# A change to a kernel

A Trainium2 kernel in raw Bass for eight cores. Each change is traced through the code before it is run; then its result is given, and at the end why.

## The inputs

From the reference program:

~~~python
D_MODEL = 1024
BATCH = 1
SEQ = 1024
DEPTH = 1
HEAD_DIM = 64
ATTN_WIDTH = D_MODEL // 2
CONV_WIDTH = D_MODEL - ATTN_WIDTH
N_Q_HEADS = ATTN_WIDTH // HEAD_DIM
N_KV_HEADS = 2
GQA_GROUP = N_Q_HEADS // N_KV_HEADS
KV_WIDTH = N_KV_HEADS * HEAD_DIM
WINDOW = 128
BLOCK = 128
ROT_DIM = HEAD_DIM // 4
ROPE_THETA = 500000.0
CONV_W = 3
D_FF = 2816
N_MOD = 9
LN_EPS = 1e-5
DN_ALPHA = (2.0 * DEPTH) ** 0.25
DN_BETA = (8.0 * DEPTH) ** -0.25
IN_WIDTH = ATTN_WIDTH + 2 * KV_WIDTH + 3 * CONV_WIDTH
kernel_name = "hybrid_swa_sink_shortconv_macaron_deepnorm_adaln"
_drawn_inputs = setup_inputs
def setup_inputs(seed: int = 0) -> dict:
    key = jax.random.key(seed)
    ks = jax.random.split(key, 20)
    nrm = lambda k, shape, s: jax.random.normal(k, shape, jnp.float32) * s
    L, D = DEPTH, D_MODEL
    x = jax.random.normal(ks[0], (BATCH, SEQ, D), jnp.float32)
    c = jax.random.normal(ks[1], (BATCH, D), jnp.float32)
    offsets = jax.random.randint(ks[2], (BATCH, 1), 0, 1024, dtype=jnp.int32)
    positions = offsets + jnp.arange(SEQ, dtype=jnp.int32)[None, :]
    return {
        "x": x,
        "c": c,
        "positions": positions,
        "w_ada": nrm(ks[3], (L, D, N_MOD * D), 0.1 * D ** -0.5),
        "b_ada": nrm(ks[4], (L, N_MOD * D), 0.01),
        "ffn1_w_gate_up": nrm(ks[5], (L, D, 2 * D_FF), D ** -0.5),
        "ffn1_w_down": nrm(ks[6], (L, D_FF, D), DN_BETA * D_FF ** -0.5),
        "ln1_g": 1.0 + nrm(ks[7], (L, D), 0.02),
        "ln1_b": nrm(ks[8], (L, D), 0.02),
        "w_in": nrm(ks[9], (L, D, IN_WIDTH), D ** -0.5),
        "conv_w": nrm(ks[10], (L, CONV_W, CONV_WIDTH), CONV_W ** -0.5),
        "attn_sinks": nrm(ks[11], (L, N_Q_HEADS), 1.0),
        "w_out": nrm(ks[12], (L, D, D), DN_BETA * D ** -0.5),
        "ln2_g": 1.0 + nrm(ks[13], (L, D), 0.02),
        "ln2_b": nrm(ks[14], (L, D), 0.02),
        "ffn2_w_gate_up": nrm(ks[15], (L, D, 2 * D_FF), D ** -0.5),
        "ffn2_w_down": nrm(ks[16], (L, D_FF, D), DN_BETA * D_FF ** -0.5),
        "ln3_g": 1.0 + nrm(ks[17], (L, D), 0.02),
        "ln3_b": nrm(ks[18], (L, D), 0.02),
    }
def setup_inputs(seed=0):
    import zlib
    import numpy as np
    out = dict(_drawn_inputs(seed))
    spreads = {}
    factors = {'b_ada': 5.093,
     'attn_sinks': 8.0,
     'ln2_g': 2.714,
     'ln2_b': 2.839,
     'ln3_g': 2.878,
     'ln3_b': 2.903}
    for name, (base, spread) in spreads.items():
        noise = np.random.default_rng([zlib.crc32(name.encode()), seed]).standard_normal(out[name].shape)
        drawn = base * np.exp(spread * noise) if base else spread * noise
        out[name] = __import__('jax').numpy.asarray(drawn.astype(out[name].dtype))
    for name, factor in factors.items():
        out[name] = (out[name] * factor).astype(out[name].dtype)
    return out
~~~

## The kernel

This version passes the check below. Parts that the changes do not touch are left out, as marked.

~~~python
from contextlib import ExitStack
import numpy as np
import concourse.bass as bass
import concourse.mybir as mybir
from concourse.alu_op_type import AluOpType as ALU
F32 = mybir.dt.float32
F32R = mybir.dt.float32r
I32 = mybir.dt.int32
ACT = mybir.ActivationFunctionType
AXX = mybir.AxisListType.X
CORES = 8
P = 128
D = 1024
SEQ = 1024
KT = D // P
HALF = 512
D_FF = 2816
CHUNK = 256
FC = D_FF // CHUNK
FT = CHUNK // P
HEAD_DIM = 64
N_HEADS = 8
PAIRS = N_HEADS // 2
HEAD_ORDER = [h for j in range(PAIRS) for h in (j, j + PAIRS)]
ATTN_W = 512
CONV_W = 512
KV_W = 128
# ... lines 28 to 30 left out
CH = CONV_W // P
# ... lines 32 to 34 left out
ALPHA = 2.0 ** 0.25
# ... lines 36 to 45 left out
OWN, HALO = 0, 1
TOK = (slice(P, 2 * P), slice(0, P))
PIECE = 1024
GU = 4
PER_CHUNK = GU + FT
MIX0 = PER_CHUNK * FC
Q_P = MIX0
KV_P = Q_P + 4
B_P = KV_P + 2
U_P = (B_P + 4, B_P + 8)
C_P = (B_P + 6, B_P + 10)
OUT_P = B_P + 12
# ... lines 58 to 71 stand in the diff
HALVES_OF = [2, 3, 2, 3, 2, 3, 2, 3, 3, 3, 0]
LOADED_STRIPS = 17
# ... lines 74 to 90 left out
    at, out = FIRST_HALVES, []
# ... lines 92 to 96 left out
HALVES = half_ranges()
# ... lines 98 to 100 left out
G2 = 2 * FC
def release_table():
    out, parts = {}, []
# ... lines 104 to 108 left out
    for c in range(FC):
        n0, before = PER_CHUNK * c, [PER_CHUNK * c - FT] if c else []
        if c + 1 < FC:
            chunk(n0, 2 * c + 1, before)
# ... lines 113 to 119 stand in the diff
    out |= {Q_P + 3: ("q", 1), KV_P + 1: ("kv", 2), C_P[0] + 1: ("uc", 2), B_P + 3: ("b", 1), C_P[1] + 1: ("uc", 4),
            OUT_P + KT - 1: ("out", 1)}
# ... lines 122 to 125 left out
    return out | {n: ("part", i + 1) for i, n in enumerate(parts)}
QUARTERS = 4 * (len(STRIPS) - LOADED_STRIPS)
# ... lines 128 to 134 stand in the diff
            q += 1
    assert q == N_PIECES + QUARTERS
# ... lines 137 to 143 stand in the diff
    return slot_at(PLACE[n])
def raw_before(n):
    return max((i for i in range(PLACE[n]) if slot_at(i) == raw_slot(n)), default=None)
# ... lines 147 to 160 stand in the diff
    with ExitStack() as ctx:
        def sb(name, shape, dt=F32):
            return ctx.enter_context(nc.sbuf_tensor(name, shape, dt))
        def sem(name):
            return ctx.enter_context(nc.semaphore(name))
        raw = sb("raw", [P, RAW_SLOTS, PIECE])
        w_hi = sb("w_hi", [P, SPLIT_SLOTS, PIECE], F32R)
        w_lo = sb("w_lo", [P, SPLIT_SLOTS, PIECE], F32R)
        arena = sb("arena", [P, STRIP_SLOTS * STRIP])
        h_hi = sb("h_hi", [P, KT, 2 * P], F32R)
        h_lo = sb("h_lo", [P, KT, 2 * P], F32R)
        x = [sb("x_own", [P, D]), sb("x_halo", [P, D])]
        gate_row = sb("gate_row", [P, 3, D])
# ... lines 174 to 178 left out
        a_hi = sb("a_hi", [P, 2, FT, P], F32R)
        a_lo = sb("a_lo", [P, 2, FT, P], F32R)
# ... lines 181 to 188 left out
        affine = sb("affine", [P, 3, 2, KT])
# ... lines 190 to 198 left out
        def raw_place(n):
            i = raw_slot(n) - RAW_SLOTS
            return raw[:, i + RAW_SLOTS, :] if i < 0 else arena[:, PIECE * i:PIECE * (i + 1)]
        used = [0]
        def scratch(n):
            used[0] += n
            assert used[0] <= STRIP_SLOTS * STRIP
            return arena[:, used[0] - n:used[0]]
        q_sb = scratch(ATTN_W)
        kv_sb = scratch(2 * 2 * KV_W).rearrange("p (t n) -> p t n", t=2)
# ... lines 209 to 228 stand in the diff
            return (probs, late_probs)[j // 2][:, j % 2]
# ... lines 230 to 235 left out
        def down_banks(g):
            first = 2 if g >= G2 or g % 2 == HALO else 0
            return bank[first:first + 2]
        sum_bank = bank[7]
        q_bank, kv_bank, qT_bank, kT_bank, attn_bank, b_bank, bT_bank = (bank[i] for i in (4, 5, 0, 1, 5, 4, 6))
        out_banks = bank[2:4]
# ... lines 242 to 248 left out
        s_raw = [sem(f"piece_loaded{i}") for i in range(WIDE_SLOTS)]
        s_strip = [sem(f"strip_loaded{i}") for i in range(STRIP_SLOTS)]
        s_hi = sem("piece_hi")
        s_lo_v = sem("piece_lo_by_vector")
        s_lo_p = sem("piece_lo_by_gpsimd")
        s_part = sem("first_piece_of_a_product_used")
# ... lines 255 to 268 left out
        s_table = sem("rope_tables_ready")
# ... lines 270 to 275 stand in the diff
        s_tr = sem("product_transposed")
        s_ahi = sem("act_hi_ready")
        s_alo = sem("act_ready")
        s_down = sem("down_done")
        s_dhalf = sem("first_half_before_ln_done")
        s_norm = sem("halves_normalised")
        s_q = sem("q_done")
        s_kv = sem("kv_done")
        s_qc = sem("q_copied")
# ... lines 285 to 292 left out
        s_p = sem("probs_ready")
# ... lines 294 to 300 stand in the diff
        s_z = sem("z_ready")
        s_b = sem("b_done")
# ... lines 303 to 310 stand in the diff
        s_store = sem("rows_stored")
# ... lines 312 to 317 stand in the diff
            else:
                eng.wait_ge(s_mod, MOD_COUNT[i])
        block = ctx.enter_context(nc.Block())
        @block.sync
        def _(sp):
# ... lines 323 to 333 stand in the diff
                sp.dma_start(raw_place(n), t["weights"][PLACE[n]]).then_inc(s_raw[raw_slot(n)], 16)
            def load_half(m):
                before = m - STRIP_SLOTS
                if before >= 0:
                    sp.wait_ge(s_acc, acc_count(4 * (before + 1)))
                sp.dma_start(strip_slot(m), t["strips"][m].rearrange("p (k n) -> p k n", n=HALF)
                             ).then_inc(s_strip[m % STRIP_SLOTS], 16)
            sp.dma_start(cols[:], t["cols"][:, :]).then_inc(s_cols, 16)
# ... lines 342 to 354 left out
            load_piece(3)
            for n in range(GU, PER_CHUNK):
# ... lines 357 to 368 stand in the diff
                sp.dma_start(out[:, HALF * i:HALF * (i + 1)], x[OWN][:, HALF * i:HALF * (i + 1)]).then_inc(s_done, 16)
            sp.wait_ge(s_done, 32)
        @block.tensor
        def _(pe):
            def three(ps, st_hi, st_lo, mv_hi, mv_lo, first, last):
                pe.matmul(ps, st_hi, mv_hi, start=first, stop=False)
# ... lines 375 to 381 stand in the diff
                             first, last)
            def turn_rows(step):
                stage, tile, half = step
# ... lines 385 to 387 left out
                else:
                    pe.wait_ge(s_norm, {(1, OWN): 0, (1, HALO): 2, (2, OWN): 4}[stage, tile] + half + 1)
# ... lines 390 to 431 left out
            def turn_product(g):
                pe.wait_ge(s_prod, g + 1)
                if g >= 1:
                    pe.wait_ge(s_alo, g)
                for f in range(FT):
                    mm = pe.transpose(prodT_bank(g)[:, f, :], prod[:, g % 2, P * f:P * f + P], ident[:])
                mm.then_inc(s_tr, 1)
# ... lines 439 to 482 left out
            for c in range(1, FC):
# ... lines 484 to 495 left out
                else:
                    down(halo - 2)
# ... lines 498 to 513 stand in the diff
                    mm.then_inc(s_part, 1)
            def kv(tile):
                pe.wait_ge(s_prod, 2 * FC)
                if tile == HALO:
# ... lines 518 to 527 stand in the diff
                        mm.then_inc(s_part, 1)
# ... lines 529 to 577 stand in the diff
                elif j == 2:
                    pe.wait_ge(s_msk, 2)
                for h in range(2):
                    r = slice(HEAD_DIM * h, HEAD_DIM * (h + 1))
                    mm = pe.matmul(score_banks[:, h, 2 * P * (j % 2):2 * P * (j % 2 + 1)], qT[r, j, :], kT[r, :], start=True, stop=True)
                mm.then_inc(s_score, 1)
            def turn_probs(j):
                pe.wait_ge(s_p, j + 1)
                if j >= 2:
                    pe.wait_ge(s_pTc, j - 1)
                for h in range(2):
                    for k in range(2):
                        at = 2 * P * h + P * k
                        mm = pe.transpose(bank[j % 2][:, at:at + P], probs_of(j)[:, h, P * k:P * k + P], ident[:])
                mm.then_inc(s_pT, 1)
            def values(j):
                pe.wait_ge(s_pTc, j + 1)
                for h in range(2):
                    for k, tile in enumerate((HALO, OWN)):
                        v0 = KV_W + HEAD_DIM * h
                        mm = pe.matmul(attn_bank[HEAD_DIM * h:HEAD_DIM * (h + 1), P * j:P * j + P],
                                       kv_sb[:, tile, v0:v0 + HEAD_DIM], probsT[:, j % 2, h, k, :], start=k == 0, stop=k == 1)
                mm.then_inc(s_pv, 1)
            def turn_b():
                pe.wait_ge(s_bc, 1)
                pe.wait_ge(s_z, 3)
                for i in range(CH):
# ... lines 605 to 621 stand in the diff
                b = (bank[7], b_bank)[i % 2] if ln == 1 else (bank[0], bank[1])[i % 2]
# ... lines 623 to 638 stand in the diff
                    if k == 1:
                        pe.wait_ge(s_z, CH)
                    norm_row(k - 1, 1)
            for k in range(split, KT):
                mm = project(k, 0)
            mm.then_inc(s_dhalf, 1)
            for k in range(split, KT):
                project(k, 1).then_inc(s_out if k == KT - 1 else s_part, 1)
# ... lines 647 to 671 left out
            down(g)
        @block.scalar
# ... lines 674 to 684 stand in the diff
                    act.wait_ge(s_prod, g - 1)
                act.activation(sg[:, g % 2, :], gu_bank(g)[:, 0:CHUNK], ACT.Silu).then_inc(s_sg, 1)
            def act_hi(g):
# ... lines 688 to 695 stand in the diff
                e = H_STEPS.index(step)
                act.wait_ge(s_tx, e + 1)
                if stage == 0:
# ... lines 699 to 711 stand in the diff
                stage = strip // 6
                factor = 1.0 if stage == 1 else 0.5
                if i == 4:
                    act.wait_ge(s_h, 4)
                act.activation(gate_row[:, stage, HALF * (strip % 2):HALF * (strip % 2 + 1)], sum_bank[:], ACT.Identity,
                               bias=half_c[:, stage % 2:stage % 2 + 1], scale=factor).then_inc(s_gate, 1)
# ... lines 718 to 758 left out
            first_products(HALVES[0])
            for n in range(PER_CHUNK + GU, 2 * PER_CHUNK):
# ... lines 761 to 767 stand in the diff
                silu(own)
                act_hi(halo - 2)
# ... lines 770 to 774 left out
                if c + 1 < FC:
# ... lines 776 to 781 left out
                    first_products(HALVES[c][2:])
                    hi(n + 4)
# ... lines 784 to 797 stand in the diff
                act.wait_ge(s_kv, tile + 1)
# ... lines 799 to 809 stand in the diff
            def copy_u(i):
# ... lines 811 to 817 stand in the diff
                for h in range(2):
                    act.activation(probs_of(j)[:, h, :], probs_of(j)[:, h, :], ACT.Exp, bias=s[:, 2 + h:3 + h],
                                   accum_out=s[:, 6 + h:7 + h])
                act.activation(s[:, 8:10], s[:, 4:6], ACT.Exp).then_inc(s_exp, 1)
            def copy_probsT(j):
# ... lines 823 to 825 left out
# ... lines 826 to 866 stand in the diff
# ... lines 867 to 879 left out
        def _(dve):
            chain = [0]
            def step(ins, wait=True):
                ins.then_inc(s_chain, 1)
                chain[0] += 1
                if wait:
# ... lines 886 to 893 stand in the diff
                i = m // 2
                dve.wait_ge(s_strip[m % STRIP_SLOTS], 16 * (m // STRIP_SLOTS + 1))
                part, a = strip_slot(m), acc[:, i % 2, :]
# ... lines 897 to 905 left out
            def late_products(q):
                n, i = N_PIECES + q, LOADED_STRIPS + q // 4
                part, a = raw_place(n).rearrange("p (k n) -> p k n", n=HALF), acc[:, i % 2, :]
                dve.wait_ge(s_raw[raw_slot(n)], 16 * raw_count(n))
                for k in range(2):
                    kt = 2 * (q % 4) + k
                    c = cond[:, kt:kt + 1]
                    if kt == 0:
                        dve.tensor_scalar(a, part[:, k, :], c, None, ALU.mult).then_inc(s_acc, 1)
                    else:
                        dve.wait_ge(s_acc, acc_count(8 * i + kt))
                        dve.scalar_tensor_tensor(a, part[:, k, :], c, a, ALU.mult, ALU.add).then_inc(s_acc, 1)
# ... lines 918 to 945 left out
            def h_step(hs):
                stage, tile, half = hs
                e = H_STEPS.index(hs)
                if e in BY_SCALAR:
                    dve.wait_ge(s_mh, BY_SCALAR.index(e) + 1)
                hi, lo_ = (a[:, 4 * half:4 * half + 4, TOK[tile]] for a in (h_hi, h_lo))
                step(dve.tensor_copy(hi, h_tmp(e)))
                dve.tensor_tensor(lo_, h_tmp(e), hi.bitcast(F32), ALU.subtract).then_inc(s_h, 1)
            def modulate(hs):
                stage, tile, half = hs
                e = H_STEPS.index(hs)
                dve.wait_ge(s_tx, e + 1)
# ... lines 958 to 966 stand in the diff
                    dve.wait_ge(s_tr, g - 1)
                dve.tensor_tensor(prod[:, g % 2, :], sg[:, g % 2, :], gu_bank(g)[:, CHUNK:], ALU.mult).then_inc(s_prod, 1)
# ... lines 969 to 983 stand in the diff
# ... lines 984 to 988 left out
                for i in range(NEWTON_STEPS):
# ... lines 990 to 997 stand in the diff
                for i in range(2):
                    at = slice(HALF * i, HALF * (i + 1))
                    dve.tensor_scalar(x[tile][:, at], x[tile][:, at], ln_s[:, li, 20:21], ln_s[:, li, 21:22], ALU.mult, ALU.add
                                      ).then_inc(s_norm, 1)
            def residual(ln, i):
                at = slice(HALF * (i % 2), HALF * (i % 2 + 1))
# ... lines 1004 to 1066 left out
            for m in HALVES[0]:
# ... lines 1068 to 1074 stand in the diff
                    lo(n)
# ... lines 1076 to 1092 left out
            act_lo(own)
# ... lines 1094 to 1107 stand in the diff
                cos, sin = (a[:, tile, :].unsqueeze(1).to_broadcast([P, n, ROT]) for a in (cos_t, sin_t))
# ... lines 1109 to 1112 left out
                dve.tensor_tensor(heads[:, :, 0:ROT], straight, swapped, ALU.add).then_inc(s_rope, 1)
                roped[0] += 1
                dve.wait_ge(s_rope, roped[0])
# ... lines 1116 to 1122 stand in the diff
            dve.wait_ge(s_table, 2)
            dve.wait_ge(s_qc, 1)
# ... lines 1125 to 1139 stand in the diff
                for tap in (1, 2):
                    step(dve.scalar_tensor_tensor(conv[:, i, :], z[:, i, tap:tap + P], w[tap], conv[:, i, :], ALU.mult,
                                                  ALU.add))
            def softmax_max(j):
                s, p = at_s[:, j, :], probs_of(j)
                dve.wait_ge(s_score, j + 2 - j % 2)
# ... lines 1146 to 1152 stand in the diff
                dve.wait_ge(s_msk, j + 1)
# ... lines 1154 to 1157 left out
            def softmax_norm(j):
                s, p = at_s[:, j, :], probs_of(j)
                dve.wait_ge(s_exp, j + 1)
# ... lines 1161 to 1168 stand in the diff
            softmax_norm(0)
            softmax_norm(1)
# ... lines 1171 to 1204 stand in the diff
                if c:
# ... lines 1206 to 1221 left out
            for i in range(2):
                at = slice(HALF * i, HALF * (i + 1))
                step(dve.scalar_tensor_tensor(x[OWN][:, at], x[OWN][:, at], s[:, 12:13], gain[i][:], ALU.subtract, ALU.mult),
                     i == 1)
            for i in range(2):
                at = slice(HALF * i, HALF * (i + 1))
                dve.scalar_tensor_tensor(x[OWN][:, at], x[OWN][:, at], s[:, 20:21], bias[i][:], ALU.mult, ALU.add
                                         ).then_inc(s_store, 1)
# ... lines 1230 to 1237 stand in the diff
    def pieces(w, tiles):
# ... lines 1239 to 1287 left out
        halo = x[first - P:first] if core else np.zeros((P, D), np.float32)
# ... lines 1289 to 1308 left out
~~~

## The check

Each version is built for the chip and then run in the instruction-level simulator with its race detector on. The run must end, and the outputs must be finite and agree with the reference within bounds. A version can fail by a data race, a semaphore race, a deadlock, NaN or inf, wrong values, a read of memory that it has not written, or a refusal by the build. The simulator fills memory that was never written with NaN and refuses most reads of bytes that still belong to an earlier tile. The race detector takes semaphore waits and drains, with what follows from them, as order. Queue order serves between TensorE's matmuls and transposes, except in the row-tile case below; on another engine it does not order a compute instruction's write after an earlier compute instruction's read, whatever the distance. It also counts as data races, when nothing orders them, two engines on one PSUM bank and 32-partition quadrant, reads included; two matmuls from different row tiles of one tiling mode into one bank and quadrant; and two Pool instructions in which different Q7 cores both read or both write the same 16 partitions, the cores being counted from each operand's start partition. A wait on an engine's compute instruction covers its earlier compute instructions. Most reads of SBUF or PSUM bytes last written under another tensor's name are refused, padding included.

## Change 1, to the kernel above

~~~diff
--- before.py
+++ after.py
@@ -58,14 +58,22 @@
 FFN2_0 = OUT_P + KT
 N_PIECES = FFN2_0 + PER_CHUNK * FC
 SPLIT_SLOTS = 12
+AHEAD = 2 * PER_CHUNK
+def is_split(n):
+    return n < MIX0 or n >= FFN2_0
+def split_index(n):
+    assert is_split(n)
+    return n if n < MIX0 else n - (FFN2_0 - MIX0)
+def split_piece(i):
+    return i if i < MIX0 else i + (FFN2_0 - MIX0)
+N_SPLIT = split_index(N_PIECES)
 ON_POOL = (set(range(GU)) | {PER_CHUNK * c + i for c in range(FC) for i in (GU, GU + 1)}
-           | {FFN2_0 + PER_CHUNK * c + GU + 1 for c in range(FC)}
-           | {*range(KV_P, C_P[0]), *range(U_P[1], OUT_P), *range(OUT_P, OUT_P + 3),
-              *range(FFN2_0, FFN2_0 + GU)})
+           | {FFN2_0 + PER_CHUNK * c + GU + 1 for c in range(2, FC)}
+           | {FFN2_0 + i for i in range(2, AHEAD, 2)})
 STRIPS = [0, 2, 1, 3, 4, 5, 6, 8, 7, 9, 10, 11, 12, 14, 13, 15, 16, 17]
 STRIP_SLOTS = 3
 STRIP = 2048
-RAW_SLOTS = 7
+RAW_SLOTS = 10
 WIDE_SLOTS = RAW_SLOTS + STRIP_SLOTS * STRIP // PIECE
 FIRST_STRIPS = 4
 FIRST_HALVES = 2 * FIRST_STRIPS
@@ -113,7 +121,7 @@
         else:
             parts.extend(before)
             chunk(n0, 2 * c + 1, [n0 + GU])
-    parts += [*range(Q_P, Q_P + 3), B_P, B_P + 1, KV_P, B_P + 2]
+    parts += [*range(Q_P, Q_P + 3), *range(B_P, B_P + 3), KV_P]
     for i in range(2):
         parts += [U_P[i], U_P[i] + 1, C_P[i]]
     parts += range(OUT_P, OUT_P + KT - 1)
@@ -128,7 +136,9 @@
 QUARTERS_AFTER = {C_P[0] + 1: QUARTERS}
 def stream():
     out, q = [], N_PIECES
-    for n in range(N_PIECES):
+    early = PER_CHUNK
+    for n in [*range(MIX0), *range(FFN2_0, FFN2_0 + early), *range(MIX0, OUT_P), *range(FFN2_0 + early, FFN2_0 + AHEAD),
+              *range(OUT_P, FFN2_0), *range(FFN2_0 + AHEAD, N_PIECES)]:
         out.append(n)
         for _ in range(QUARTERS_AFTER.get(n, 0)):
             out.append(q)
@@ -137,7 +147,7 @@
     return out
 STREAM = stream()
 PLACE = {n: i for i, n in enumerate(STREAM)}
-FIRST_WIDE = PLACE[FFN2_0]
+FIRST_WIDE = PLACE[FFN2_0 + AHEAD]
 def slot_at(i):
     return i % RAW_SLOTS if i < FIRST_WIDE else (RAW_SLOTS + i - FIRST_WIDE) % WIDE_SLOTS
 def raw_slot(n):
@@ -147,14 +157,16 @@
 def raw_count(n):
     return sum(slot_at(i) == raw_slot(n) for i in range(PLACE[n] + 1))
 RELEASED = release_table()
-LO_COUNT = {n: sum((m in ON_POOL) == (n in ON_POOL) for m in range(n + 1)) for n in range(N_PIECES)}
+LO_COUNT = {n: sum(is_split(m) and (m in ON_POOL) == (n in ON_POOL) for m in range(n + 1))
+            for n in range(N_PIECES) if is_split(n)}
 MOD_COUNT = [sum(not is_gate(s) for s in STRIPS[:i + 1]) for i in range(len(STRIPS))]
 GATE_COUNT = [sum(is_gate(s) for s in STRIPS[:i + 1]) for i in range(len(STRIPS))]
 H_STEPS = [(0, OWN, 0), (0, HALO, 0), (0, OWN, 1), (0, HALO, 1), (1, OWN, 0), (1, OWN, 1), (1, HALO, 0), (1, HALO, 1),
            (2, OWN, 0), (2, OWN, 1)]
-BY_SCALAR = [e for e, (stage, _, half) in enumerate(H_STEPS) if stage == 0 or half == 1]
+BY_SCALAR = [e for e, (stage, _, half) in enumerate(H_STEPS) if stage == 0 or (stage == 2 and half == 1)]
+SPLIT_STEPS = [step for step in H_STEPS if step[0] != 1]
 def h_count(*step):
-    return H_STEPS.index(step) + 1
+    return SPLIT_STEPS.index(step) + 1
 def acc_count(k_tiles):
     return k_tiles - min(LOADED_STRIPS, -(-k_tiles // KT))
 def build(nc, t, out):
@@ -209,20 +221,26 @@
         qT = scratch(ATTN_W).rearrange("p (j n) -> p j n", n=P)
         kT = scratch(2 * P)
         probs = scratch(2 * 2 * 2 * P).rearrange("p (s h k) -> p s h k", s=2, h=2)
+        h_own = scratch(KT * (P + 2)).rearrange("p (k n) -> p k n", k=KT)
         probsT = scratch(2 * 2 * 2 * P).rearrange("p (s h k q) -> p s h k q", s=2, h=2, k=2)
         u_sb = scratch(2 * (P + 2)).rearrange("p (s n) -> p s n", s=2)
         z = scratch(CH * (P + 2)).rearrange("p (i n) -> p i n", i=CH)
-        ln_tmp = scratch(D)
-        late_probs = ln_tmp.rearrange("p (s h k) -> p s h k", s=2, h=2)
+        late_probs = x[HALO][:].rearrange("p (s h k) -> p s h k", s=2, h=2)
+        at_sb = x[HALO][:, 0:ATTN_W].rearrange("p (j n) -> p j n", n=P)
+        h_halo = gate_row[:, 0, :].rearrange("p (k n) -> p k n", k=KT)
         conv = sg[:].rearrange("p a (i n) -> p (a i) n", n=P)
         mask = prod[:, 0, :]
         rope_tmp = acc[:, 0, 0:2 * N_HEADS * ROT].rearrange("p (a h r) -> p a h r", a=2, h=N_HEADS)
         b_sb = q_sb
-        at_hi, at_lo = (a[:].rearrange("p a b n -> p (a b) n") for a in (a_hi, a_lo))
-        conv_hi, conv_lo = (a[:, 0:CH, TOK[HALO]] for a in (h_hi, h_lo))
         def h_tmp(e):
-            place = ln_tmp if 4 <= e < 8 else gate_row[:, 0, :]
-            return place[:, HALF * (e % 2):HALF * (e % 2 + 1)].rearrange("p (d n) -> p d n", d=4)
+            return gate_row[:, 0, HALF * (e % 2):HALF * (e % 2 + 1)].rearrange("p (d n) -> p d n", d=4)
+        def h_place(step):
+            stage, tile, half = step
+            if stage != 1:
+                return h_tmp(H_STEPS.index(step))
+            if tile == OWN:
+                return h_own[:, 4 * half:4 * half + 4, 2:P + 2]
+            return h_halo[:, 4 * half:4 * half + 4, :]
         bank_pair = [ctx.enter_context(nc.psum_tensor(f"banks{2 * i}_{2 * i + 1}", [P, 2, HALF], F32)) for i in range(4)]
         bank = [bank_pair[i // 2][:, i % 2, :] for i in range(8)]
         def probs_of(j):
@@ -270,6 +288,9 @@
         s_tx = sem("rows_transposed")
         s_mh = sem("rows_modulated")
         s_h = sem("h_ready")
+        s_hm_v = sem("mixer_h_by_vector")
+        s_hm_a = sem("mixer_h_by_scalar")
+        s_edge = sem("conv_history_placed")
         s_gu = sem("gate_up_done")
         s_sg = sem("silu_done")
         s_prod = sem("product_done")
@@ -294,7 +315,6 @@
         s_pT = sem("probs_transposed")
         s_pTc = sem("probsT_copied")
         s_pv = sem("values_done")
-        s_athi = sem("attn_hi_ready")
         s_at = sem("attn_ready")
         s_uc = sem("uc_done")
         s_u = sem("u_copied")
@@ -303,8 +323,6 @@
         s_bc = sem("b_copied")
         s_bT = sem("b_transposed")
         s_cprod = sem("conv_gated")
-        s_chi = sem("conv_hi_ready")
-        s_conv = sem("conv_ready")
         s_out = sem("out_projected")
         s_row = sem("ln_row_spread")
         s_rowuse = sem("ln_row_used")
@@ -312,6 +330,10 @@
         s_done = sem("output_stored")
         def wait_lo(eng, n):
             eng.wait_ge(s_lo_p if n in ON_POOL else s_lo_v, LO_COUNT[n])
+        def wait_released(eng, n):
+            what, count = RELEASED[n]
+            eng.wait_ge({"part": s_part, "gate_up": s_gu, "down": s_down, "q": s_q, "kv": s_kv, "uc": s_uc, "b": s_b,
+                         "out": s_out}[what], count)
         def wait_summed_read(eng, i):
             if is_gate(STRIPS[i]):
                 eng.wait_ge(s_gate, GATE_COUNT[i])
@@ -323,11 +345,14 @@
             def load_piece(n):
                 if raw_before(n) is not None:
                     before = STREAM[raw_before(n)]
-                    if before < N_PIECES:
+                    if before < N_PIECES and is_split(before):
                         wait_lo(sp, before)
+                    elif before < N_PIECES:
+                        wait_released(sp, before)
                     else:
                         sp.wait_ge(s_acc, acc_count(8 * LOADED_STRIPS + 2 * (before - N_PIECES + 1)))
-                if n == FFN2_0:
+                if n == STREAM[FIRST_WIDE]:
+                    sp.wait_ge(s_uc, CH)
                     sp.wait_ge(s_bT, 1)
                     sp.wait_ge(s_pv, PAIRS)
                     sp.wait_ge(s_cprod, 1)
@@ -357,12 +382,14 @@
                 load_piece(n)
             for c in range(FC):
                 for i in range(PER_CHUNK):
-                    load_piece(PER_CHUNK * (c + 1) + i)
+                    load_piece(STREAM[PER_CHUNK * (c + 1) + i])
                     if i % 2 and i // 2 < len(HALVES[c]):
                         load_half(HALVES[c][i // 2])
+            for n in STREAM[MIX0 + PER_CHUNK:PLACE[B_P]]:
+                load_piece(n)
             sp.wait_ge(s_tr, 2 * FC - 1)
             sp.dma_start(mask, t["mask"][:, :]).then_inc(s_mask, 16)
-            for n in STREAM[MIX0 + PER_CHUNK:]:
+            for n in STREAM[PLACE[B_P]:]:
                 load_piece(n)
             for i in range(2):
                 sp.wait_ge(s_store, i + 1)
@@ -375,7 +402,17 @@
                 pe.matmul(ps, st_hi, mv_lo, start=False, stop=False)
                 return pe.matmul(ps, st_lo, mv_hi, start=False, stop=last)
             def w(n, width):
-                return [a[:, n % SPLIT_SLOTS, :].rearrange("p (k n) -> p k n", n=width) for a in (w_hi, w_lo)]
+                s = split_index(n) % SPLIT_SLOTS
+                return [a[:, s, :].rearrange("p (k n) -> p k n", n=width) for a in (w_hi, w_lo)]
+            def wait_loaded(n):
+                pe.wait_ge(s_raw[raw_slot(n)], 16 * raw_count(n))
+            def mixer_h(tile, k):
+                return h_own[:, k, 2:P + 2] if tile == OWN else h_halo[:, k, :]
+            def wait_mixer_h(tile, half):
+                pe.wait_ge(s_hm_a if half else s_hm_v, tile + 1)
+            def direct(ps, tile, n, width, k, k_in_piece):
+                w_raw = raw_place(n).rearrange("p (k n) -> p k n", n=width)[:, k_in_piece]
+                return pe.matmul(ps, mixer_h(tile, k), w_raw, start=k == 0, stop=k == KT - 1)
             def by_tokens(ps, tile, n, width, k, k_in_piece, first, last):
                 hi, lo = w(n, width)
                 return three(ps, h_hi[:, k, TOK[tile]], h_lo[:, k, TOK[tile]], hi[:, k_in_piece], lo[:, k_in_piece],
@@ -498,16 +535,16 @@
                     turn_product(own)
                     down(own)
                     gate_up(halo, every)
-            turn_product(2 * FC - 1)
             turn_rows((1, OWN, 0))
             turn_rows((1, OWN, 1))
+            turn_product(2 * FC - 1)
             down(2 * FC - 1)
             for k in every:
                 if k % 2 == 0:
-                    wait_lo(pe, Q_P + k // 2)
+                    wait_loaded(Q_P + k // 2)
                 if k % 4 == 0:
-                    pe.wait_ge(s_h, h_count(1, OWN, k // 4))
-                mm = by_tokens(q_bank, OWN, Q_P + k // 2, HALF, k, k % 2, k == 0, k == KT - 1)
+                    wait_mixer_h(OWN, k // 4)
+                mm = direct(q_bank, OWN, Q_P + k // 2, HALF, k, k % 2)
                 if k == KT - 1:
                     mm.then_inc(s_q, 1)
                 elif k % 2:
@@ -518,10 +555,9 @@
                     pe.wait_ge(s_kvc, 1)
                 for k in every:
                     if k % 4 == 0:
-                        wait_lo(pe, KV_P + k // 4)
-                        pe.wait_ge(s_h, h_count(1, tile, k // 4))
-                    mm = by_tokens(kv_bank[:, 2 * KV_W * tile:2 * KV_W * (tile + 1)], tile, KV_P + k // 4, 2 * KV_W, k,
-                                   k % 4, k == 0, k == KT - 1)
+                        wait_loaded(KV_P + k // 4)
+                        wait_mixer_h(tile, k // 4)
+                    mm = direct(kv_bank[:, 2 * KV_W * tile:2 * KV_W * (tile + 1)], tile, KV_P + k // 4, 2 * KV_W, k, k % 4)
                     if k == KT - 1:
                         mm.then_inc(s_kv, 1)
                     elif k % 4 == 3 and tile == HALO:
@@ -529,49 +565,48 @@
             def b_gate(ks):
                 for k in ks:
                     if k % 2 == 0:
-                        wait_lo(pe, B_P + k // 2)
-                    mm = by_tokens(b_bank, OWN, B_P + k // 2, HALF, k, k % 2, k == 0, k == KT - 1)
+                        wait_loaded(B_P + k // 2)
+                    mm = direct(b_bank, OWN, B_P + k // 2, HALF, k, k % 2)
                     if k == KT - 1:
                         mm.then_inc(s_b, 1)
                     elif k % 2:
                         mm.then_inc(s_part, 1)
             kv(OWN)
+            pe.wait_ge(s_qc, 1)
+            b_gate(low)
             turn_rows((1, HALO, 0))
             turn_rows((1, HALO, 1))
+            b_gate(high)
             pe.wait_ge(s_rope, 1)
             for j in range(PAIRS):
                 mm = pe.transpose(qT_bank[:, P * j:P * j + P], q_sb[:, P * j:P * j + P], ident[:])
             mm.then_inc(s_qkT, 1)
-            pe.wait_ge(s_qc, 1)
-            b_gate(low)
-            kv(HALO)
             def turn_k(tile):
                 pe.wait_ge(s_rope, 2 + tile)
                 if tile == HALO:
                     pe.wait_ge(s_qkTc, 2)
                 pe.transpose(kT_bank[:, TOK[tile]], kv_sb[:, tile, 0:KV_W], ident[:]).then_inc(s_qkT, 1)
-            def conv_inputs(i, between=()):
-                if i >= 2:
+            def conv_inputs(i):
+                if i == 0:
+                    pe.wait_ge(s_alo, 2 * FC)
+                    pe.wait_ge(s_edge, 1)
+                elif i == 1:
+                    wait_summed_read(pe, LOADED_STRIPS - 1)
+                else:
                     pe.wait_ge(s_z, i - 1)
-                else:
-                    pe.wait_ge(s_alo, 2 * FC)
-                    wait_summed_read(pe, LOADED_STRIPS - 1)
                 at = slice(P * (i % 2), P * (i % 2) + P)
                 for m, n0 in enumerate((U_P[i // 2], C_P[i // 2])):
                     for k in every:
                         n = n0 + k // 4
-                        hi, lo = w(n, CHUNK)
                         if k % 4 == 0:
-                            wait_lo(pe, n)
-                        mm = three(bank[6 + i % 2][:, 2 * P * m:2 * P * (m + 1)], hi[:, k % 4, at], lo[:, k % 4, at],
-                                   h_hi[:, k, :], h_lo[:, k, :], k == 0, k == KT - 1)
+                            wait_loaded(n)
+                        w_raw = raw_place(n).rearrange("p (k n) -> p k n", n=CHUNK)
+                        mm = pe.matmul(bank[6 + i % 2][:, 2 * P * m:2 * P * m + P + 2], w_raw[:, k % 4, at], h_own[:, k, :],
+                                       start=k == 0, stop=k == KT - 1)
                         if m and k == KT - 1:
                             mm.then_inc(s_uc, 1)
                         elif i % 2 and k % 4 == 3:
                             mm.then_inc(s_part, 1)
-                    if m == 0:
-                        for action, j in between:
-                            action(j)
             def score(j):
                 if j == 0:
                     pe.wait_ge(s_qkTc, 3)
@@ -605,17 +640,25 @@
                     mm = pe.transpose(bT_bank[:, P * i:P * i + P], b_sb[:, P * i:P * i + P], ident[:])
                 mm.then_inc(s_bT, 1)
             turn_k(OWN)
-            b_gate(high)
+            kv(HALO)
+            conv_inputs(0)
             turn_k(HALO)
-            conv_inputs(0, [(score, 0), (score, 1)])
-            conv_inputs(1, [(score, 2), (score, 3)])
-            conv_inputs(2, [(turn_probs, 0), (turn_probs, 1)])
+            score(0)
+            score(1)
+            conv_inputs(1)
+            score(2)
+            score(3)
+            conv_inputs(2)
+            turn_probs(0)
+            turn_probs(1)
+            conv_inputs(3)
             values(0)
             values(1)
             turn_probs(2)
             turn_probs(3)
-            conv_inputs(3, [(values, 2), (values, 3)])
             turn_b()
+            values(2)
+            values(3)
             def norm_row(i, ln):
                 if i >= 2:
                     pe.wait_ge(s_rowuse, 4 * (ln - 1) + i - 1)
@@ -623,16 +666,15 @@
                 spread_row(b, 1 + 2 * ln + i // 2, i % 2).then_inc(s_row, 1)
             pe.wait_ge(s_msk, PAIRS)
             def project(k, i):
-                hi, lo = w(OUT_P + k, D)
-                wait_lo(pe, OUT_P + k)
-                a, b = (at_hi[:, k, :], at_lo[:, k, :]) if k < PAIRS else (conv_hi[:, k - PAIRS, :], conv_lo[:, k - PAIRS, :])
-                at = slice(HALF * i, HALF * (i + 1))
-                return three(out_banks[i], a, b, hi[:, 0, at], lo[:, 0, at], k == 0, k == KT - 1)
+                wait_loaded(OUT_P + k)
+                a = at_sb[:, k, :] if k < PAIRS else conv[:, k - PAIRS, :]
+                return pe.matmul(out_banks[i], a, raw_place(OUT_P + k)[:, HALF * i:HALF * (i + 1)], start=k == 0,
+                                 stop=k == KT - 1)
             pe.wait_ge(s_at, 1)
             split = KT - 3
             for k in range(split):
                 if k == PAIRS:
-                    pe.wait_ge(s_conv, 1)
+                    pe.wait_ge(s_cprod, 1)
                 project(k, 0)
                 project(k, 1).then_inc(s_part, 1)
                 if k:
@@ -674,11 +716,10 @@
         def _(act):
             def hi(n):
                 act.wait_ge(s_raw[raw_slot(n)], 16 * raw_count(n))
-                if n >= SPLIT_SLOTS:
-                    what, count = RELEASED[n - SPLIT_SLOTS]
-                    act.wait_ge({"part": s_part, "gate_up": s_gu, "down": s_down, "q": s_q, "kv": s_kv, "uc": s_uc, "b": s_b,
-                                 "out": s_out}[what], count)
-                act.activation(w_hi[:, n % SPLIT_SLOTS, :], raw_place(n), ACT.Copy).then_inc(s_hi, 1)
+                i = split_index(n)
+                if i >= SPLIT_SLOTS:
+                    wait_released(act, split_piece(i - SPLIT_SLOTS))
+                act.activation(w_hi[:, i % SPLIT_SLOTS, :], raw_place(n), ACT.Copy).then_inc(s_hi, 1)
             def silu(g):
                 act.wait_ge(s_gu, g + 1)
                 if g >= 2:
@@ -688,8 +729,6 @@
                 act.wait_ge(s_tr, g + 1)
                 if g >= 2:
                     act.wait_ge(s_down, g - 1)
-                if g == G2 or g == G2 + 1:
-                    act.wait_ge(s_out, 1)
                 act.activation(a_hi[:, g % 2], prodT_bank(g), ACT.Copy).then_inc(s_ahi, 1)
             def modulate(step):
                 stage, tile, half = step
@@ -699,13 +738,17 @@
                     act.wait_ge(s_mod, 2 * half + 2)
                 else:
                     act.wait_ge(s_aff, stage)
-                if e >= 2:
+                if 2 <= e < 4:
                     act.wait_ge(s_h, e - 1)
+                if stage == 1 and tile == HALO:
+                    act.wait_ge(s_norm, 4)
+                if stage == 2:
+                    act.wait_ge(s_kv, 2)
                 for d in range(4):
                     k = 4 * half + d
-                    ins = act.activation(h_tmp(e)[:, d, :], bank[2 * tile + half][:, P * d:P * d + P], ACT.Identity,
+                    ins = act.activation(h_place(step)[:, d, :], bank[2 * tile + half][:, P * d:P * d + P], ACT.Identity,
                                          bias=affine[:, stage, 1, k:k + 1], scale=affine[:, stage, 0, k:k + 1])
-                ins.then_inc(s_mh, 1)
+                ins.then_inc(s_hm_a if stage == 1 else s_mh, 1)
             def gate_out(i):
                 strip = STRIPS[i]
                 act.wait_ge(s_sum, i + 1)
@@ -761,7 +804,7 @@
                 hi(n)
             for c in range(1, FC):
                 own, halo = 2 * c + OWN, 2 * c + HALO
-                n = PER_CHUNK * (c + 1)
+                n = split_piece(PER_CHUNK * (c + 1))
                 hi(n)
                 hi(n + 1)
                 first_products(HALVES[c][0:1])
@@ -784,14 +827,14 @@
                     hi(n + 5)
                 else:
                     act_hi(own)
-                    for i in range(2, PER_CHUNK):
+                    for i in range(2, GU):
                         hi(n + i)
             last = 2 * FC - 1
             silu(last)
+            for n in range(FFN2_0 + GU, FFN2_0 + PER_CHUNK):
+                hi(n)
+            modulate((1, OWN, 1))
             act_hi(last)
-            modulate((1, OWN, 1))
-            for n in range(B_P, B_P + 4):
-                hi(n)
             act.wait_ge(s_q, 1)
             act.activation(q_sb, q_bank, ACT.Copy).then_inc(s_qc, 1)
             def copy_kv(tile):
@@ -799,11 +842,10 @@
                 act.activation(kv_sb[:, tile], kv_bank[:, 2 * KV_W * tile:2 * KV_W * (tile + 1)], ACT.Copy).then_inc(s_kvc, 1)
             copy_kv(OWN)
             modulate((1, HALO, 1))
+            act.wait_ge(s_b, 1)
             act.wait_ge(s_qkT, 1)
+            act.activation(b_sb, b_bank, ACT.Copy).then_inc(s_bc, 1)
             act.activation(qT, quarters(0), ACT.Copy).then_inc(s_qkTc, 1)
-            for n in range(U_P[0], U_P[1]):
-                hi(n)
-            copy_kv(HALO)
             def copy_kT(tile):
                 act.wait_ge(s_qkT, 2 + tile)
                 act.activation(kT[:, TOK[tile]], kT_bank[:, TOK[tile]], ACT.Copy).then_inc(s_qkTc, 1)
@@ -811,7 +853,7 @@
                 act.wait_ge(s_uc, i + 1)
                 if i >= 2:
                     act.wait_ge(s_z, i - 1)
-                act.activation(u_sb[:, i % 2, :], bank[6 + i % 2][:, P - 2:2 * P], ACT.Copy).then_inc(s_u, 1)
+                act.activation(u_sb[:, i % 2, :], bank[6 + i % 2][:, 0:P + 2], ACT.Copy).then_inc(s_u, 1)
             def exps(j):
                 act.wait_ge(s_max, j + 1)
                 s = at_s[:, j, :]
@@ -826,41 +868,30 @@
                 act.activation(probsT[:, j % 2].rearrange("p h k q -> p (h k q)"), bank[j % 2][:], ACT.Copy
                                ).then_inc(s_pTc, 1)
             copy_kT(OWN)
-            act.wait_ge(s_b, 1)
-            act.activation(b_sb, b_bank, ACT.Copy).then_inc(s_bc, 1)
+            copy_kv(HALO)
+            copy_u(0)
             copy_kT(HALO)
-            hi(U_P[1])
-            hi(U_P[1] + 1)
             exps(0)
             exps(1)
-            copy_u(0)
-            hi(C_P[1])
-            hi(C_P[1] + 1)
             copy_u(1)
+            for n in range(FFN2_0 + PER_CHUNK, FFN2_0 + PER_CHUNK + 2):
+                hi(n)
             exps(2)
-            exps(3)
             copy_probsT(0)
             copy_probsT(1)
+            exps(3)
             copy_u(2)
             copy_probsT(2)
             copy_probsT(3)
-            hi(OUT_P)
-            hi(OUT_P + 1)
+            copy_u(3)
             act.wait_ge(s_pv, PAIRS)
-            act.activation(at_hi, attn_bank.rearrange("p (j n) -> p j n", n=P), ACT.Copy).then_inc(s_athi, 1)
-            copy_u(3)
-            hi(OUT_P + 2)
-            hi(OUT_P + 3)
-            act.wait_ge(s_cprod, 1)
-            act.activation(conv_hi, conv, ACT.Copy).then_inc(s_chi, 1)
-            for n in range(OUT_P + 4, OUT_P + KT):
-                hi(n)
-            for n in range(FFN2_0, FFN2_0 + PER_CHUNK):
+            act.activation(at_sb, attn_bank.rearrange("p (j n) -> p j n", n=P), ACT.Copy).then_inc(s_at, 1)
+            for n in range(FFN2_0 + PER_CHUNK + 2, FFN2_0 + AHEAD):
                 hi(n)
             modulate((2, OWN, 1))
             for c in range(FC):
                 g, n = G2 + c, FFN2_0 + PER_CHUNK * (c + 1)
-                more = c + 1 < FC
+                more = 0 < c and c + 1 < FC
                 if more:
                     hi(n)
                     hi(n + 1)
@@ -886,8 +917,8 @@
                     dve.wait_ge(s_chain, chain[0])
             def lo(n):
                 assert n not in ON_POOL
-                dve.wait_ge(s_hi, n + 1)
-                s = n % SPLIT_SLOTS
+                dve.wait_ge(s_hi, split_index(n) + 1)
+                s = split_index(n) % SPLIT_SLOTS
                 dve.tensor_tensor(w_lo[:, s, :], raw_place(n), w_hi[:, s, :].bitcast(F32), ALU.subtract
                                   ).then_inc(s_lo_v, 1)
             def products(m, between=()):
@@ -958,9 +989,12 @@
                 dve.wait_ge(s_aff, stage)
                 for d in range(4):
                     k = 4 * half + d
-                    step(dve.tensor_scalar(h_tmp(e)[:, d, :], bank[2 * tile + half][:, P * d:P * d + P],
-                                           affine[:, stage, 0, k:k + 1], affine[:, stage, 1, k:k + 1], ALU.mult, ALU.add),
-                         d == 3)
+                    ins = dve.tensor_scalar(h_place(hs)[:, d, :], bank[2 * tile + half][:, P * d:P * d + P],
+                                            affine[:, stage, 0, k:k + 1], affine[:, stage, 1, k:k + 1], ALU.mult, ALU.add)
+                    if stage == 1 and d == 3:
+                        ins.then_inc(s_hm_v, 1)
+                    else:
+                        step(ins, d == 3)
             def product(g):
                 dve.wait_ge(s_sg, g + 1)
                 if g >= 2:
@@ -969,15 +1003,14 @@
             def act_lo(g):
                 dve.wait_ge(s_ahi, g + 1)
                 dve.tensor_tensor(a_lo[:, g % 2], prodT_bank(g), a_hi[:, g % 2].bitcast(F32), ALU.subtract).then_inc(s_alo, 1)
-            def layer_norm(li, stage, tile, banks, whole, count, between=None):
+            def layer_norm(li, stage, tile, banks, whole, count):
                 s = ln_s[:, li, :]
                 at = [slice(HALF * i, HALF * (i + 1)) for i in range(2)]
-                tmp = gate_row[:, 0, :] if stage else ln_tmp
                 dve.wait_ge(s_gate, 2 * stage + 2)
                 for i in range(2):
                     dve.wait_ge(whole if i else s_dhalf, count if i else li + 1)
-                    step(dve.tensor_tensor(tmp[:, at[i]], banks[i][:], gate_row[:, stage, at[i]], ALU.mult))
-                    step(dve.scalar_tensor_tensor(x[tile][:, at[i]], x[tile][:, at[i]], ALPHA, tmp[:, at[i]], ALU.mult,
+                    step(dve.tensor_tensor(banks[i][:], banks[i][:], gate_row[:, stage, at[i]], ALU.mult))
+                    step(dve.scalar_tensor_tensor(x[tile][:, at[i]], x[tile][:, at[i]], ALPHA, banks[i][:], ALU.mult,
                                                   ALU.add))
                     step(dve.bn_stats(s[:, 6 * i:6 * i + 6], x[tile][:, at[i]]), i == 1)
                 step(dve.bn_aggr(s[:, 12:14], s[:, 0:12]))
@@ -990,8 +1023,6 @@
                     r, new = (s[:, 17:18], s[:, 19:20]) if i % 2 == 0 else (s[:, 19:20], s[:, 17:18])
                     step(dve.tensor_scalar(s[:, 18:19], r, r, s[:, 14 + i:15 + i], ALU.mult, ALU.mult))
                     step(dve.tensor_scalar(new, s[:, 18:19], -3.0, r, ALU.add, ALU.mult))
-                    if between and i == 1:
-                        between()
                 step(dve.tensor_scalar(s[:, 20:21], s[:, 19:20], (-0.5) ** NEWTON_STEPS, None, ALU.mult), False)
                 step(dve.tensor_scalar(s[:, 21:22], s[:, 19:20], s[:, 12:13], -(-0.5) ** NEWTON_STEPS, ALU.mult, ALU.mult))
             def normalise(li, tile):
@@ -1068,7 +1099,7 @@
                 products(m)
             for c in range(1, FC):
                 own, halo = 2 * c + OWN, 2 * c + HALO
-                halves, n = HALVES[c], PER_CHUNK * (c + 1)
+                halves, n = HALVES[c], split_piece(PER_CHUNK * (c + 1))
                 if halves:
                     products(halves[0], (n, n + 1))
                 else:
@@ -1094,14 +1125,11 @@
             for stage in (1, 2):
                 dve.wait_ge(s_mod, 4 * (stage + 1))
                 affine_cols(stage, slice(0, KT))
-            lo(Q_P + 2)
-            lo(Q_P + 3)
-            layer_norm(0, 0, OWN, down_banks(own), s_down, own + 1, lambda: product(halo))
+            layer_norm(0, 0, OWN, down_banks(own), s_down, own + 1)
             normalise(0, OWN)
+            product(halo)
+            modulate((1, OWN, 0))
             act_lo(halo)
-            modulate((1, OWN, 0))
-            h_step((1, OWN, 0))
-            h_step((1, OWN, 1))
             roped = [0]
             def rope(heads, tile):
                 n, r = heads.shape[1], ROT // 2
@@ -1116,7 +1144,6 @@
             def rope_k(tile):
                 dve.wait_ge(s_kvc, tile + 1)
                 rope(kv_sb[:, tile, 0:KV_W].rearrange("p (h n) -> p h n", n=HEAD_DIM), tile)
-            dve.wait_ge(s_h, h_count(1, OWN, 1))
             layer_norm(1, 0, HALO, down_banks(halo), s_down, halo + 1)
             normalise(1, HALO)
             dve.wait_ge(s_sum, LOADED_STRIPS)
@@ -1125,15 +1152,16 @@
             rope(q_sb.rearrange("p (h n) -> p h n", n=HEAD_DIM), OWN)
             rope_k(OWN)
             modulate((1, HALO, 0))
-            h_step((1, HALO, 0))
-            h_step((1, HALO, 1))
-            lo(C_P[0])
-            lo(C_P[0] + 1)
+            lo(FFN2_0 + 3)
+            dve.wait_ge(s_hm_v, 2)
+            dve.wait_ge(s_hm_a, 2)
+            dve.tensor_copy(h_own[:, :, 0:2], h_halo[:, :, P - 2:P]).then_inc(s_edge, 1)
+            lo(FFN2_0 + 5)
             rope_k(HALO)
             def short_conv(i):
                 w = [cols[:, COL_TAPS + CH * tap + i:COL_TAPS + CH * tap + i + 1] for tap in range(3)]
                 dve.wait_ge(s_u, i + 1)
-                dve.tensor_tensor(z[:, i, :], u_sb[:, i % 2, :], bank[6 + i % 2][:, 3 * P - 2:], ALU.mult).then_inc(s_z, 1)
+                dve.tensor_tensor(z[:, i, :], u_sb[:, i % 2, :], bank[6 + i % 2][:, 2 * P:3 * P + 2], ALU.mult).then_inc(s_z, 1)
                 dve.wait_ge(s_z, i + 1)
                 step(dve.tensor_scalar(z[:, i, 0:2], z[:, i, 0:2], cols[:, COL_PAST:COL_PAST + 1], None, ALU.mult))
                 step(dve.tensor_scalar(conv[:, i, :], z[:, i, 0:P], w[0], None, ALU.mult))
@@ -1146,7 +1174,7 @@
                 if j == 0:
                     dve.wait_ge(s_mask, 16)
                 if j >= 2:
-                    dve.wait_ge(s_h, h_count(1, HALO, 1))
+                    dve.wait_ge(s_tx, H_STEPS.index((1, HALO, 1)) + 1)
                 ps = score_banks[:, :, 2 * P * (j % 2):2 * P * (j % 2 + 1)]
                 dve.scalar_tensor_tensor(p, ps, SCALE, mask.unsqueeze(1).to_broadcast([P, 2, 2 * P]), ALU.mult, ALU.add
                                          ).then_inc(s_msk, 1)
@@ -1161,8 +1189,8 @@
                 step(dve.tensor_tensor(s[:, 10:12], s[:, 6:8], s[:, 8:10], ALU.add))
                 step(dve.reciprocal(s[:, 12:14], s[:, 10:12]))
                 dve.tensor_tensor(p, p, s[:, 12:14].unsqueeze(2).to_broadcast([P, 2, 2 * P]), ALU.mult).then_inc(s_p, 1)
-            for q in range(3):
-                late_products(q)
+            late_products(0)
+            late_products(1)
             softmax_max(0)
             softmax_max(1)
             short_conv(0)
@@ -1171,34 +1199,28 @@
             softmax_max(2)
             softmax_max(3)
             short_conv(1)
+            late_products(2)
+            lo(FFN2_0 + PER_CHUNK + 1)
             softmax_norm(2)
             softmax_norm(3)
+            short_conv(2)
             late_products(3)
-            short_conv(2)
-            dve.wait_ge(s_athi, 1)
-            dve.tensor_tensor(at_lo, attn_bank[:].rearrange("p (j n) -> p j n", n=P), at_hi.bitcast(F32), ALU.subtract
-                              ).then_inc(s_at, 1)
             short_conv(3)
             dve.wait_ge(s_bT, 1)
             dve.tensor_tensor(conv, conv, quarters(6), ALU.mult).then_inc(s_cprod, 1)
-            lo(OUT_P + PAIRS - 1)
-            dve.wait_ge(s_chi, 1)
-            dve.tensor_tensor(conv_lo, conv, conv_hi.bitcast(F32), ALU.subtract).then_inc(s_conv, 1)
-            lo(OUT_P + PAIRS)
             for i in range(4):
                 residual(1, i)
-                if i < 3:
-                    lo(OUT_P + PAIRS + 1 + i)
+                if i < 2:
+                    lo(FFN2_0 + PER_CHUNK + 3 + 2 * i)
             dve.wait_ge(s_rowuse, 4)
             layer_norm(2, 1, OWN, out_banks, s_out, 1)
             normalise(2, OWN)
             modulate((2, OWN, 0))
             h_step((2, OWN, 0))
             h_step((2, OWN, 1))
-            lo(FFN2_0 + 4)
             for c in range(FC):
                 g, n = G2 + c, FFN2_0 + PER_CHUNK * (c + 1)
-                more = c + 1 < FC
+                more = 0 < c and c + 1 < FC
                 if more:
                     lo(n)
                     lo(n + 1)
@@ -1230,8 +1252,8 @@
         @block.gpsimd
         def _(pool):
             for n in sorted(ON_POOL):
-                pool.wait_ge(s_hi, n + 1)
-                s = n % SPLIT_SLOTS
+                pool.wait_ge(s_hi, split_index(n) + 1)
+                s = split_index(n) % SPLIT_SLOTS
                 pool.tensor_tensor(w_lo[:, s, :], raw_place(n), w_hi[:, s, :].bitcast(F32), ALU.subtract
                                    ).then_inc(s_lo_p, 1)
 def weight_pieces(w1, d1, w_in, w_out, w2, d2, w_ada):
~~~

### Trace

1. Hunks in diff order.
   - Constants: `AHEAD = 12`, `is_split`, `split_index`, `split_piece`; new `ON_POOL`; `RAW_SLOTS` 7 to 10, so `WIDE_SLOTS` is 16.
   - `release_table`: the B parts now come before `KV_P`.
   - `stream`: FFN2 pieces 0..5 go before the mixer pieces, 6..11 before `OUT_P`. `FIRST_WIDE` moves.
   - `LO_COUNT` counts split pieces only. `h_count` uses `SPLIT_STEPS`.
   - Scratch: `h_own` added, `ln_tmp` gone, `late_probs` and `at_sb` in `x[HALO]`, `h_halo` in `gate_row[:, 0]`.
   - Semaphores: `s_hm_v`, `s_hm_a`, `s_edge` in; `s_athi`, `s_chi`, `s_conv` out.
   - SP: `wait_released` for unsplit pieces, mask load between KV and B pieces.
   - PE: fp32 `direct` matmuls from raw slots for Q, KV, B, U, C and OUT, in a new order.
   - Scalar: new split order, `modulate` targets, copies.
   - Vector: LN temporaries in PSUM, new `lo` positions, edge copy. Pool: split indices.

2. Stream numbers. `PER_CHUNK = 6`, `MIX0 = 66`, `KV_P = 70`, `B_P = 72`, `OUT_P = 84`, `FFN2_0 = 92`. Places: FFN1 0..65; FFN2 0..5 at 66..71; Q 72..75; KV 76, 77; B 78..81; U0 82, 83; C0 84, 85; quarters 86..89; U1 90, 91; C1 92, 93; FFN2 6..11 at 94..99; OUT 100..107. `FIRST_WIDE` is 108, in slot 10. Place 114 takes slot 0, previously place 100, and place 122 takes slot 8, previously place 98. The indexing is coherent.

3. Does the arena still hold the scratch? The printed allocations are 512+512+512+256+1024+1040+1024+260+520 = 5660 floats of 6144. They fit.

4. SBUF as a whole. raw 40960, w_hi and w_lo 98304, arena 24576, h_hi and h_lo 16384, x 8192, gate_row 12288, a_hi and a_lo 4096: 204800 bytes. `sg`, `prod` and `acc` are declared in omitted lines; their uses suggest 2048+2048+4096, giving 212992, which is the 208 KiB the Trainium skill calls usable on its SBUF page when the 16 KiB descriptor scratch is reserved. `ident` and small tensors would come on top. Neither those declarations nor this build's scratch reservation is printed. A refusal is therefore a real risk, but the total cannot be completed.

5. Are all FFN2 splits issued once? Scalar does 0,1 and 2,3 in the last FFN1 trip, then 4,5, then 6,7, then 8..11; `more` begins at c=1 with piece 12. Vector does 0,1, then 3, 5, 7, 9, 11. Pool has 2, 4, 6, 8, 10. Every printed early piece has one owner.

6. Do the part counts match PE order? Q gives three, `b_gate(low)` and `b_gate(high)` together three, and kv(HALO) one at k=3. Odd conv inputs give U, U+1, C; OUT gives seven. This matches `parts += [*range(Q_P, Q_P + 3), *range(B_P, B_P + 3), KV_P]` and the lines after it.

7. Is a raw slot reused while TensorE reads it directly? Such a predecessor goes to `wait_released`. U0 at place 82 has slot 2, whose predecessor is Q at place 72, released by a part increment. That closes the reuse of direct pieces. `direct` itself takes SBUF fp32 operands and a 512-column output in one bank, which is legal.

8. Does a raw slot that follows a split piece close as well? Places 78..81 hold B_P..B_P+3. Their predecessors are places 68..71, FFN2_0+2..+5. For each, SP runs `wait_lo(sp, before)`.
   - B_P waits for FFN2_0+2, on Pool.
   - B_P+1, place 79, slot 9, waits for FFN2_0+3. That piece is absent from `ON_POOL`, so the wait is on `s_lo_v` at `LO_COUNT[FFN2_0 + 3]`.
   - B_P+2 waits for FFN2_0+4, on Pool; B_P+3 for FFN2_0+5, on Vector.

9. Where does Vector run `lo(FFN2_0 + 3)`? After `rope_k(OWN)` and `modulate((1, HALO, 0))`. The omitted FFN1 loop is not an earlier place: the old code split the corresponding Q_P+3 explicitly after that loop, and a second split here would upset the count. So its place on the queue is behind the modulation.

10. What does that modulation need? Vector's `modulate` has `dve.wait_ge(s_tx, e + 1)`. The step (1, HALO, 0) has e=6, so `s_tx >= 7`. PE raises it in `turn_rows((1, HALO, 0))`.

11. What stands before that on PE? The order is `kv(OWN)`, `pe.wait_ge(s_qc, 1)`, `b_gate(low)`, then `turn_rows((1, HALO, 0))`. In `b_gate`, k=0 does `wait_loaded(B_P)` and k=2 does `wait_loaded(B_P + 1)`. The definition of `low` is not printed. Its pairing with `high`, and activation halves of four k-tiles, indicate k=0..3, which reaches B_P+1.

12. This closes a ring. PE holds at k=2 for B_P+1. SP does not issue that DMA before Vector has split FFN2_0+3. Vector is held at `s_tx >= 7`, and PE raises that only after `b_gate(low)`. TensorE's reordering of weight loads does not help, since the sequencer itself is held. SP's queue also keeps B_P+2 and everything later behind the held load.

13. Could Scalar or Pool break the ring? Pool writes only `s_lo_p`. Scalar is past `copy_kv(OWN)` and waits in `modulate((1, HALO, 1))` for `s_tx >= 8`, also behind PE. Neither raises `s_lo_v` or loads B_P+1. With seven slots B_P+1 followed another place, and the old B pieces did not sit behind these FFN2 splits.

14. Other places, briefly. B_P+3 needs `lo(FFN2_0 + 5)`, after the edge copy, which needs both halo transposes; those precede `b_gate(high)`, so this wait alone is not cyclic. The edge copy reads `h_halo` after `s_hm_v >= 2` and `s_hm_a >= 2`, covering both halves. The U/C moving operand is 130 columns at 0 and 256, inside one bank, and `short_conv` reads 256..385, the same columns. LN in PSUM takes one PSUM input per instruction.

15. Weighing. The ring of steps 8 to 12 does not depend on timing, given `low` of four k-tiles. The space total is a build risk that would be met earlier if it applies, but rests on unseen declarations and reservation. The forecast is a deadlock in the mixer: PE before B_P+1, SP before its load, Vector before the halo transpose.

Verdict before the run: it deadlocks (chance of passing: 5 in 100).

### Result

The version deadlocked.

~~~text
DeadlockException: Deadlock detected!
simulate(): machine quiescent with 52 timeline(s) still parked — deadlock:
  core 0 I-1672: parked on SemWait { wait: SyncWait { sync_type: semaphore, id: 115, ant_name: Some("piece_loaded9"), wait_mode: sem_ge_imm, wait_value: Some(128), wait_reg: None }, receive_overhead_ns: 29 }
  core 0 I-272: parked on SemWait { wait: SyncWait { sync_type: semaphore, id: 126, ant_name: Some("piece_lo_by_vector"), wait_mode: sem_ge_imm, wait_value: Some(43), wait_reg: None }, receive_overhead_ns: 0 }
  core 0 I-2922: parked on SemWait { wait: SyncWait { sync_type: semaphore, id: 144, ant_name: Some("rows_transposed"), wait_mode: sem_ge_imm, wait_value: Some(8), wait_reg: None }, receive_overhead_ns: 4 }
  core 0 I-3939: parked on SemWait { wait: SyncWait { sync_type: semaphore, i
~~~

## Trying a fix

Steps 8 to 13 found this ring. PE is parked on piece_loaded9 at 128, the eighth load of slot 9 and so B_P+1; SP on piece_lo_by_vector at 43, LO_COUNT[FFN2_0 + 3]; Scalar on rows_transposed at 8. The message is cut inside its fourth entry, before the semaphore's name. FFN2_0+3 must be split before Vector's halo work.

~~~diff
--- before.py
+++ after.py
@@ -1126,4 +1126,5 @@
                 dve.wait_ge(s_mod, 4 * (stage + 1))
                 affine_cols(stage, slice(0, KT))
+            lo(FFN2_0 + 3)
             layer_norm(0, 0, OWN, down_banks(own), s_down, own + 1)
             normalise(0, OWN)
@@ -1153,5 +1154,4 @@
             rope_k(OWN)
             modulate((1, HALO, 0))
-            lo(FFN2_0 + 3)
             dve.wait_ge(s_hm_v, 2)
             dve.wait_ge(s_hm_a, 2)
~~~

Scalar issues hi(FFN2_0 + 3) in the last FFN1 trip, before silu(last), so the moved split needs nothing from the mixer. It takes the place where lo(Q_P + 3) stood, with the same split index 69, and the order of s_lo_v counts stays 0, 1, 3, 5. SP can then load B_P+1. The split of FFN2_0+5 needs only transposes that precede b_gate(high). Later races or wrong values that the stop hid remain the main risk. Chance of passing: 77 in 100.

The patched version passed the check.

The run confirms that the ring is gone; the patched version was not run on a chip. The patch cures the fault. It gives up only placement: Vector's first layer norm now queues behind this split. The forecast's "needs only transposes" is too narrow: before `lo(FFN2_0 + 5)`, Vector also passes `rope_k(OWN)`, which waits for the KV copy. That work, too, needs nothing from `b_gate(high)`, so no second place needs mending.

## Why change 1 failed

The deciding rule comes from the code: a wait must not depend on work queued behind it. Before the change, with seven slots, `B_P + 1` had place 73 in slot 3, and its predecessor was place 66, `Q_P`. The Q pieces were split before Vector's halo modulation.

A chip would hang too (not run): the Trainium skill's page on debugging hangs names unsatisfiable semaphore waits as a cause.

The trace in hindsight. The forecast was right. Steps 8 to 12 decided it, and they hold. The places, the slots, the arena sum 5660 and the byte sum 204800 recount correctly. Step 11 guessed `low` as four k-tiles; the parked load wait supports it. Steps 5 and 9 rested on the left-out FFN1 loop; the unmet Vector count supports step 9. Step 4 raised a possible space refusal on unseen declarations; the simulation started, so the build accepted the buffers, and the patched version changes none of them. Step 14's finding that piece 5 closes no ring stands: the patched version leaves that split where it was and passed.

To carry over. When a change reorders a stream of loads or resizes its ring of slots, recompute each slot's predecessor and check that the instruction freeing it does not sit, on its own engine's queue, behind work that needs the new load.
